# A change to a kernel

A Trainium2 kernel in raw Bass. Each change is traced through the code before it is run; then its result is given, and at the end why.

## The inputs

From the reference program:

~~~python
D_MODEL = 1024
BATCH = 1
SEQ = 1024
DEPTH = 1
MEM_LEN = 256
EXPAND = 2
D_MIX = EXPAND * D_MODEL
GLA_HEADS = 4
GLA_HEAD_K = 128
GLA_HEAD_V = 256
GLA_KEY_WIDTH = GLA_HEADS * GLA_HEAD_K
GLA_VAL_WIDTH = GLA_HEADS * GLA_HEAD_V
GLA_LOWRANK = 16
GLA_GATE_TAU = 16.0
HGRN_HEADS = 4
HGRN_HEAD_DIM = 128
HGRN_WIDTH = HGRN_HEADS * HGRN_HEAD_DIM
LB_FLOOR = 1e-30
XATTN_HEADS = 4
XATTN_HEAD_DIM = 128
XATTN_WIDTH = XATTN_HEADS * XATTN_HEAD_DIM
SPLIT_SIZES = (GLA_KEY_WIDTH, GLA_KEY_WIDTH, GLA_VAL_WIDTH, GLA_LOWRANK,
               HGRN_WIDTH, HGRN_WIDTH, HGRN_WIDTH,
               XATTN_WIDTH,
               D_MIX)
D_IN_PROJ = 6160
CHUNK = 16
NORM_EPS = 1e-6
GRID_W = 64
CTX_LEN = 256
N_MIXERS = 2
N_CONV_LAYERS = (DEPTH + N_MIXERS - 1) // N_MIXERS
N_DELTA_LAYERS = DEPTH // N_MIXERS
CONV_WIDTH = 31
DN_HEADS = 8
DN_HEAD_DIM = D_MODEL // DN_HEADS
DN_SHORT_CONV = 5
DN_CHUNK = 64
N_DIRS = 2
DN_QKV = 3 * D_MODEL
FFN_HIDDEN = 4 * D_MODEL
EPS = 1e-6
def setup_inputs(seed=0):
    out = dict(first_inputs(seed))
    for name, value in second_inputs(seed + 1).items():
        if name != "x":
            out[name + "_2"] = value
    return out
def setup_inputs(seed=0):
    import zlib
    import numpy as np
    out = dict(_drawn_inputs(seed))
    spreads = {}
    factors = {'gla_b_gate': 3.319,
     'norm1_g_2': 8.0,
     'norm2_g_2': 17.492,
     'final_g_2': 19.491,
     'conv_b_pw1_2': 8.0,
     'conv_b_dw_2': 8.0,
     'conv_ln_g_2': 23.051,
     'conv_ln_b_2': 23.63,
     'conv_b_pw2_2': 40.894}
    for name, (base, spread) in spreads.items():
        noise = np.random.default_rng([zlib.crc32(name.encode()), seed]).standard_normal(out[name].shape)
        drawn = base * np.exp(spread * noise) if base else spread * noise
        out[name] = __import__('jax').numpy.asarray(drawn.astype(out[name].dtype))
    for name, factor in factors.items():
        out[name] = (out[name] * factor).astype(out[name].dtype)
    return out
~~~

## The kernel

This version passes the check below. Parts that the changes do not touch are left out, as marked.

~~~python
from collections import Counter
from contextlib import ExitStack
import numpy as np
import concourse.bass as bass
from concourse import mybir
F32 = mybir.dt.float32
F32R = mybir.dt.float32r
U8 = mybir.dt.uint8
ALU = mybir.AluOpType
ACT = mybir.ActivationFunctionType
AXX = mybir.AxisListType.X
T = 1024
# ... lines 13 to 28 left out
NM_ = 5
# ... lines 30 to 41 left out
MOD_LATE = 5.0
NMOD = 5
TURN = 2.5
# ... lines 45 to 56 left out
def unit_plan():
    plan = [("glr",)]
    for h in range(4):
        plan += [("gq", h), ("gk", h), ("gv", h, 0), ("gv", h, 1)]
        if h == 0:
            plan += [("mk", i) for i in range(4)] + [("mv", i) for i in range(4)]
# ... lines 63 to 71 stand in the diff
    for h in range(2):
        for f in range(8):
            plan += [("pa", f, h), ("pg", f, h)]
    mlp = [[], []]
    for h in range(2):
        mlp[h] += [("w1", i, h) for i in range(GT)]
        for g in range(AHEAD_GROUPS):
            if g + 1 < AHEAD_GROUPS:
                mlp[h] += [("w1", (g + 1) * GT + i, h) for i in range(GT)]
            elif h:
# ... lines 82 to 107 left out
class Plan:
    def __init__(self):
        self.order, self.nth, self.kinds = [], {}, Counter()
# ... lines 111 to 113 left out
    def piece(self, kind, *a):
        for eng in ("dve", "pool"):
            model = "sq_add3" if kind == "sq_add" and a[0] == 3 else kind
            if model in COST[eng]:
                self.now[eng] = max(self.now[eng], 0 if kind in ("tap", "ptap") else self.now["pe"]) + COST[eng][model]
        self.kinds[kind] += 1
        self.nth[(kind,) + a] = self.kinds[kind]
        self.order.append((kind,) + a)
# ... lines 122 to 126 left out
def make_plan():
    P = Plan()
    piece, take = P.piece, P.take
    G, S, O = Ring([0, 1, 2]), Ring([3, 4]), Ring([6, 7])
    n_units = len(UNITS)
    loaded, split, ended = [4], [0], P.ended
    at_unit, put, window = [0], [], [3]
    now = P.now
    lanes = {"dve": [], "pool": []}
    ahead, pace = [AHEAD], [PASS]
    def u_split():
        q = split[0]
        while loaded[0] <= q:
# ... lines 140 to 146 left out
    def u_advance(j):
        while loaded[0] < min(n_units, j + NW) and loaded[0] - NW in ended:
            u_load()
        while split[0] < min(n_units, j + window[0], loaded[0]):
            u_split()
    def u_get(*kind):
        while put:
            ended[put.pop()] = ("put_back",)
        while is_ahead(UNITS[at_unit[0]]):
# ... lines 156 to 169 left out
    def later(us, work):
        due.append((now["pe"] + us, work))
        due.sort(key=lambda d: d[0])
    def after(us, *a):
        later(us, lambda: piece(*a))
    def next_due():
        due.pop(0)[1]()
    credit, rate, turn = [0.0, 0.0], [0.5, 0.0], [0]
    def tick(us):
        while due and now["pe"] >= due[0][0]:
            next_due()
        credit[0] += rate[0] * us
        while credit[0] >= 1.0 and (bg or bg2):
# ... lines 183 to 186 left out
        while credit[1] >= 1.0 and bg3:
            credit[1] -= step_in(bg3)
        now["pe"] += us
        for lane in lanes:
            while lanes[lane] and now[lane] < now["pe"] + ahead[0]:
# ... lines 192 to 212 left out
    def mixed_up_to(n):
        while len(bg) > n:
            step_in(bg)
    def crossed_up_to(n):
        while len(bg3) > n:
            step_in(bg3)
    def drain(upto=0):
        while bg3 and (bg or bg2):
# ... lines 221 to 223 left out
        while len(bg) > upto:
            step()
        while bg2 and not upto:
# ... lines 227 to 236 left out
    def project(kind, out, n, before=None):
# ... lines 238 to 307 left out
    while not R_done[0] or len(bg2) > 1:
# ... lines 309 to 314 left out
    def finish_later(n, hh):
        started[n >= 8, hh] += 1
        def rms():
            piece("rms", n, hh)
            later(LATER[1], scale)
        def scale():
            piece("scale", n, hh)
            later(LATER[2], turn)
        tiles = 2 if n < 4 else 1
        def turn():
            while P.kinds["turn_o"] - P.kinds["ot_store"] > 4 - tiles:
                next_due()
# ... lines 327 to 330 left out
            later(LATER[3], store)
# ... lines 332 to 334 left out
        later(LATER[0], rms)
    def osb_ready(n, hh):
        while fin_n[n >= 8, hh] < started[n >= 8, hh]:
            next_due()
        while n == 8 and fin_n[False, 1] < 4:
            if due:
                next_due()
            else:
                step_in(bg)
    def linear(n):
# ... lines 345 to 357 left out
        assert ("v_out", n if n < 4 else 4 + (n - 4) // 2, 3) in P.nth
# ... lines 359 to 398 left out
    def memory():
        while bg2:
# ... lines 401 to 445 left out
    def recurrent(n):
# ... lines 447 to 449 left out
        after(FORGET[0], "forget_sig", n, 1)
        def forget():
            piece("forget", n)
            later(FORGET[2], lambda: bg.append(linear(n)))
        later(FORGET[0] + FORGET[1], forget)
    recurrent(4)
    values(4, "hi", 0)
# ... lines 457 to 459 left out
    recurrent(6)
    values(5, "hi", 1)
    recurrent(7)
    rate[0], rate[1] = RATE[2], CROSS[1]
    queries(2)
# ... lines 465 to 471 stand in the diff
            gate_unit[e] = u_get("gate", e)
        name = ("mix", e, h)
        take(ring[0], *name)
        gemm("proj", gate_unit[e], (name,), 8)
        if h:
            u_done(gate_unit[e], "mix", e, 1)
    def mix_out(e, h, first=True):
# ... lines 479 to 486 stand in the diff
            mix_out(e, h)
    mod = {"n": 0, "done": None}
    def mod_sum(least=1):
        if mod["done"] is None:
            return
# ... lines 492 to 498 left out
    def mods(n):
        mod_sum()
        for i in range(mod["n"], min(96, mod["n"] + n)):
            piece("mod", i)
            if i + NMOD < 96:
                after(MOD_LATE, "mod_load", i + NMOD)
            if i % 8 == 7:
                mod_sum(0)
                mod["done"] = (i // 8, 0)
        mod["n"] = min(96, mod["n"] + n)
# ... lines 509 to 513 left out
    def add_sq(which, f, h):
# ... lines 515 to 520 left out
        P.square[which, f, h] = (i, sq["last"].get(i))
        sq["last"][i] = (which, f, h)
        piece("sq", which, f, h)
        if which == 3 and f < 7:
            after(2.5, "sq_add", which, f, h)
        elif not is_last_square(which, f):
# ... lines 527 to 552 left out
                    out_done(out, g, f, h, last)
                if h:
                    u_done(j, out, g, 2 * j2 + 1, 1)
            if h == 0:
                between()
    rate[0] = RATE[3]
# ... lines 559 to 582 stand in the diff
    P.before_mod = max((n for n in P.use if P.use[n][0] == 5), key=lambda n: P.use[n][1])
    for i in range(NMOD):
# ... lines 585 to 601 stand in the diff
    def modulated(which, h):
        for k in range(8):
            piece(which + "_mul", h, k)
            if k:
                piece(which + "_lo", h, k - 1)
            piece(which + "_hi", h, k)
# ... lines 608 to 622 left out
    for g in range(NG):
        if g < NG - 1:
            for j2 in range(4):
                out_pair("wo", "wo_out", g, j2, None)
                mods(NMOD)
        else:
            mods(96)
            mod_sum(0)
            piece("w1_col")
# ... lines 632 to 640 stand in the diff
    up_free = [True] * 10
    pace[0], window[0] = 0.2275, NW
    co_done, hurry = {}, [False]
    rate[0] = 1.0
    def conv_dve(f, h):
# ... lines 646 to 666 left out
    def together(kinds, names):
        js = [u_get(*kind) for kind in kinds]
# ... lines 669 to 684 left out
    def means(h):
        take(S, "mean", h)
        left = list(range(8))
        while left:
# ... lines 689 to 695 left out
    def until(us):
        while now["pe"] < us and not hurry[0]:
# ... lines 698 to 730 left out
    for h in range(2):
        for f in range(8):
            while not up_free[(8 * h + f) % 10]:
# ... lines 734 to 755 left out
    def beside(work, taps):
        for n, _ in enumerate(work):
# ... lines 758 to 761 left out
    while not all((f, 0) in co_done for f in range(8)):
        lanes_step()
    hurry[0] = True
    while bg:
# ... lines 766 to 837 left out
    while not all((f, 1) in co_done for f in range(8)):
# ... lines 839 to 877 left out
    for b, name in P.before_conv.items():
        P.after_conv |= {n for n in P.use if P.use[n] == (b, P.use[name][1] + 1)}
    return P
# ... lines 881 to 889 left out
    def wait_ge(self, sem, count):
        if self.seen.get(id(sem), 0) < count:
            self.eng.wait_ge(sem, count)
            self.seen[id(sem)] = count
def build_program(nc, wall, wmod, xT, memT, vecs, gup, ident_d, masks_d, out, oscr, parts):
    es = ExitStack()
    with es:
# ... lines 897 to 899 left out
        def at(name, cols, dt, off):
            assert off + cols * size[dt] <= END, (name, off + cols * size[dt] - END)
            return nc.alloc_sbuf_tensor_at(name, [128, cols], dt, offset=off)
# ... lines 903 to 906 left out
        P = make_plan()
        nth, use, ended = P.nth, P.use, P.ended
        sig = Signals(nc, es)
# ... lines 910 to 912 left out
        K4 = 4096
        hb0 = base[0]
        HB = take("HB", 2 * 8 * T, F32R)
        WH = take("WH", NW * 1024, F32R)
        wl0 = base[0]
        WL = take("WL", NW * 1024, F32R)
        RAW = at("RAW", NW * 1024, F32, wl0)
# ... lines 920 to 925 left out
        res0 = base[0]
# ... lines 927 to 937 left out
        def cut(x, h):
            return x[:, h * 512:(h + 1) * 512]
# ... lines 940 to 958 left out
        xsq = [at(f"p0sq{i}", 1024, F32, x0 + i * K4) for i in (1, 2, 4, 5)]
        xacc = at("p0acc", 1024, F32, x0 + 3 * K4)
        dg0 = at("p0dg", 1024, F32, x0 + 4 * K4)
        macc, mdg = (at(f"mem{i}", 256, F32, x0 + 8 * K4 + i * 1024) for i in range(2))
        msq, mtm = ([at(f"mem{n}{i}", 256, F32, o + i * 1024) for i in range(2)]
                    for n, o in (("sq", x0 + 6 * K4), ("tm", x0 + 8 * K4 + 2048)))
        mraw = at("mraw", 8 * 256, F32, x0 + 9 * K4)
        mhl = [at("mhi", 8 * 256, F32R, x0 + 11 * K4), at("mlo", 8 * 256, F32R, x0 + 15 * K4)]
        mst = at("mst", 448, F32, x0 + 17 * K4)
        gupt = at("gupt", 512, F32, x0 + 17 * K4 + 2048)
        XQ = [at("XQ0", 1024, F32, x0 + 8 * K4), at("XQ1", 1024, F32, x0 + 16 * K4 + 2048)]
        o = x0 + K4
        KT_ = at("KT", 1024, F32, o)
        VB = [at(f"VB{i}", 2048, F32, o + (1 + 2 * i) * K4) for i in range(2)]
        ST = at("ST", 768, F32, o + 5 * K4)
        GLR = at("GLR", 1024, F32, o + 6 * K4)
        DUMP = at("DUMP", 256, F32, x0 + 18 * K4)
# ... lines 976 to 978 left out
        MK = at("MK", 1024, F32, o + 4 * K4)
        MV = at("MV", 1024, F32, o + 5 * K4)
        PP = at("PP", 768, F32, o + 6 * K4)
        PT = at("PT", 512, F32, o + 6 * K4 + 3072)
        sets = [[at(f"set{i}{n}", 1024, F32, res0 + (3 * i + a) * K4) for a, n in enumerate("qkg")] for i in range(2)]
        TB = at("TB", 1024, F32, res0 + 6 * K4)
        AB = at("AB", 1024, F32, res0 + 7 * K4)
# ... lines 986 to 993 left out
        def sums_of(n):
            return (R1, R2) if n >= 8 else (SS, RS)
        def decay(n, l, hh):
            if l == 0:
                return half(sets[n % 2][2], hh)
# ... lines 999 to 1006 stand in the diff
        MRAW = at("MODRAW", NMOD * 512, F32, xo + 14 * K4 + 4096)
        ACC = {1: at("ACC1", 1024, F32, xo + 2 * K4), 2: at("ACC2", 1024, F32, xo + 3 * K4)}
        SQ = {1: [at(f"SQP{i}", 512, F32, xo + i * 2048) for i in range(4)]}
        SQ[2] = SQ[1]
        DG = at("DG", 1024, F32, xo + 14 * K4)
        TM = [at(f"TM{i}", 512, F32, xo + 6 * K4 + i * 2048) for i in range(4)]
# ... lines 1013 to 1015 left out
        CO = [[at(f"CO{f}", 512, F32, x0 + (2 + f) * K2) for f in range(8)],
              [at(f"COB{f}", 512, F32, x0 + 18 * K2 + (8 + f) % 10 * UPW * 4 if f not in BY_POOL[1] else
                  x0 + 21 * K2 + 10 * UPW * 4 if f == BY_POOL[1][0] else hb0 + (8 + f) * K4 + K2) for f in range(8)]]
        YT = [[at(f"YT{h}{i}", 512, F32, (x0 + (10 + i) * K2, hb0 + (4 + i) * K4 + K2)[h]) for i in range(4)] for h in range(2)]
        LNDG = [at(f"LNDG{h}", 512, F32, (x0 + 14 * K2, hb0 + 3 * K4 + K2)[h]) for h in range(2)]
# ... lines 1021 to 1023 left out
        PR = [at(f"PR{i}", 512, F32, o) for i, o in enumerate((x0 + 18 * K2 + 10 * UPW * 4, x0 + 19 * K2 + 10 * UPW * 4,
                                                              x0 + 15 * K2, hb0 + K2, hb0 + K4 + K2,
# ... lines 1026 to 1032 left out
        def acc_of(which, h):
            return BANKS[use["acc3", h][0]] if which == 3 else cut(ACC[which], h)
# ... lines 1035 to 1042 left out
        FIN = [at(f"FIN{i}", 1024, F32, hb0 + i * K4) for i in range(8)]
# ... lines 1044 to 1048 left out
        for q, u in enumerate(UNITS):
            kind = "parts" if is_split(u) else "raw"
            at_slot[kind, q % NW] += 1
            (parts_n if is_split(u) else raw_n)[q] = at_slot[kind, q % NW]
        back_n = {q: 1 + sum(is_ahead(UNITS[p]) for p in range(q % NW, q, NW)) for q, u in enumerate(UNITS) if is_ahead(u)}
        back_of = {u[1:]: q for q, u in enumerate(UNITS) if is_ahead(u)}
        def generation(j):
            return {"pa": 1, "pg": 1, "pw2": 2, "w1": 3}.get(UNITS[j][0], 0)
        ot_n = {}
# ... lines 1058 to 1063 stand in the diff
        fin_n = {p[1:]: i for i, p in enumerate(p for p in P.order if p[0] == "rms")}
        def wait_full(w, *name):
            b, i = use[name]
            w.wait_ge(full[b], i)
        def wait_taken(w, *name):
            b, i = use[name]
            w.wait_ge(taken[b], i)
        def wait_unit_read(w, q):
# ... lines 1072 to 1074 left out
            elif name[0] == "mv_end" and name[1] < 3:
# ... lines 1076 to 1081 left out
        def pe_program(pe):
            w = Waits(pe)
            def start(name, first=True):
# ... lines 1085 to 1087 left out
                if name in P.after_conv:
                    w.wait_ge(sig["taps_end"], P.kinds["taps_end"])
# ... lines 1090 to 1110 left out
            def proj(j, k, nk, names):
                hi, lo = weights(j)
                ks = slice(k * 128, k * 128 + 128)
                gen = generation(j)
                for n, (a, part) in enumerate(((hi, 0), (hi, 1), (lo, 0))):
# ... lines 1116 to 1145 left out
            def mk(h, k, j):
                bank, done = start(("mk_out", h), k == 0)
                hi, lo = weights(j)
                w.wait_ge(sig["m_lo"], k + 1)
                for n, (a, part) in enumerate(((hi, 0), (hi, 1), (lo, 0))):
# ... lines 1151 to 1156 left out
            def mv(k, m, j):
                bank, done = start(("mv_out", m), k == 0)
                hi, lo = weights(j)
                w.wait_ge(sig["m_lo"], k + 1)
                for n, (part, b) in enumerate(((0, hi), (1, hi), (0, lo))):
# ... lines 1162 to 1167 left out
                elif k % 2 and m:
                    i.then_inc(sig["mv_unit"], 1)
            def values(v, hf, tl, k, j):
                bank, done = start(("v_out", v, hf), tl == 0 and k == 0)
                hi, lo = weights(j)
                t = 2 * hf + tl
                for n, (part, b) in enumerate(((0, hi), (1, hi), (0, lo))):
# ... lines 1175 to 1268 left out
            def pairs(j, k, f, names, rhs, wait_rhs):
                hi, lo = weights(j)
                ks = slice(k * 256 + f % 2 * 128, k * 256 + f % 2 * 128 + 128)
                for n, (a, part) in enumerate(((hi, 0), (hi, 1), (lo, 0))):
# ... lines 1273 to 1281 left out
            def wo(j, k, nk, names, g, f):
                e = 4 * g + k
                def wait_mix(part, h):
                    w.wait_ge(sig["mix_lo" if part else "mix_hi"], nth["mix", e, h])
                pairs(j, k, f, names, lambda part, h: cut(MX[e % NM_][part], h), wait_mix)
# ... lines 1287 to 1313 left out
            def all_sums(which, h):
# ... lines 1315 to 1321 left out
                for n, src in enumerate((acc, SQ[which][P.square[which, 7, h][0]][:, :])):
# ... lines 1323 to 1336 left out
            def n1_row(h):
                row(("n1_row", h), cut(DG, h), "n1_row")
            def n3_row(h):
                row(("n3_row", h), DG3[h][:, :], "n3_row")
            def n4_row(h):
                row(("n4_row", h), cut(DG4, h), "n4_row")
# ... lines 1343 to 1359 left out
            work = dict(proj=proj, x_sum=x_sum, x_row=x_row, m_sum=m_sum, m_row=m_row, mk=mk, mv=mv, values=values,
                        gate_up=gate_up, diag=diag, level=level, turn_k=turn_k, chunk=chunk, turn_o=turn_o,
                        x_score=x_score, x_turn=x_turn, x_value=x_value, wo=wo, w2=w2, mod_sum=mod_sum, n1_sum=n1_sum,
# ... lines 1363 to 1367 left out
            for kind, *a in P.order:
                if kind in work:
                    work[kind](*a)
        def wait_out_product(w):
            wait_full(w, "wo_out", 3, 7, 1)
            w.wait_ge(sig["mix_m"], nth["mix", 15, 1])
            w.wait_ge(sig["mix_lo"], nth["mix", 15, 1])
# ... lines 1375 to 1380 left out
        def wait_conv_over(w):
            w.wait_ge(sig["taps_end"], P.kinds["taps_end"])
            w.wait_ge(sig["ptap"], P.kinds["ptap"])
# ... lines 1384 to 1390 left out
        def set_free(w, n):
            if n < 2:
                wait_x_done(w)
            elif n < 8:
                wait_full(w, "o", n - 2, 7)
            elif n < 10:
# ... lines 1397 to 1413 left out
        osq_n = {p[1:]: i + 1 for i, p in enumerate(p for p in P.order if p[0] in ("chunk", "x_value"))}
        added, add_n, n = {}, {}, 0
        for p in P.order:
# ... lines 1417 to 1420 left out
        pool_taps = [p[1:] for p in P.order if p[0] == "ptap"]
        product_of, had = [], {}
        for n, (f, h, k) in enumerate(pool_taps):
# ... lines 1424 to 1427 left out
        def square_ready(w, which, f, h):
            if which < 3:
                wait_taken(w, "wo_out", 3, f, h)
                w.wait_ge(sig["mix_m"], nth["mix", 15, 1])
                w.wait_ge(sig["mix_lo"], nth["mix", 15, 1])
            elif which == 3:
# ... lines 1434 to 1441 left out
        def act_program(ac):
# ... lines 1443 to 1459 left out
            def x_row(h):
                b, i = use["x_row", h]
                wait_full(w, "x_row", h)
                copy(cut(R, h), BANKS[b]).then_inc(taken[b], 1)
# ... lines 1464 to 1482 left out
            def mv_out(m):
                b, i = use["mv_out", m]
                wait_full(w, "mv_out", m)
                copy(cut(MV, m), BANKS[b]).then_inc(taken[b], 1)
            def gate_up(h, hf):
# ... lines 1488 to 1490 left out
                ac.activation(cut(sets[h % 2][2], hf), BANKS[b], ACT.Abs, bias=vcol("b_gate", h)).then_inc(sig["gate_abs"], 1)
# ... lines 1492 to 1571 left out
            def silu_c():
                ac.activation(sc, vcols("c", 8), ACT.Silu).then_inc(sig["silu_c"], 1)
            def mod_load(i):
                if i < NMOD:
                    wait_mixers_done(w)
                else:
# ... lines 1578 to 1584 stand in the diff
                if e >= NM_:
                    wait_full(w, "wo_out", (e - NM_) // 4, 7, 1)
                elif e >= 2:
                    wait_mixers_done(w)
                elif e:
                    wait_full(w, "x_score", 10, 7)
                copy(cut(MX[m][0], h), cut(ga, h)).then_inc(sig["mix_hi"], 1)
# ... lines 1592 to 1600 left out
            def sq(which, f, h):
                square_ready(w, which, f, h)
                i, before = P.square[which, f, h]
                if before is not None and is_last_square(*before[:2]):
                    wait_full(w, f"n{before[0]}_sum", before[2])
                elif before is not None:
# ... lines 1607 to 1609 left out
            def m1_hi(h, k):
# ... lines 1611 to 1614 left out
                wait_full(w, "mix", 15, 1)
# ... lines 1616 to 1627 left out
            def glu(f, h):
# ... lines 1629 to 1631 left out
                if n < 2:
                    w.wait_ge(sig["mix_m"], nth["mix", 15, 1])
# ... lines 1634 to 1704 left out
            work = dict(x_hi_lo=x_hi_lo, split=split, x_square=x_square, x_row=x_row, m_square=m_square, m_tile=m_tile,
                        mk_out=mk_out, mv_out=mv_out, gate_up=gate_up, gate_log=gate_log, gate_exp=gate_exp, v_out=v_out,
                        bounds=bounds, forget_sig=forget_sig, turn_k=turn_k, chunk=chunk, turn_o=turn_o, x_score=x_score,
                        x_turn=x_turn, x_value=x_value, silu_c=silu_c, mod_load=mod_load, mix=mix, sq_first=sq_first, sq=sq, m1_hi=m1_hi,
# ... lines 1709 to 1713 left out
            for kind, *a in P.order:
                if kind in work:
                    work[kind](*a)
        def dve_program(dv):
            w = Waits(dv)
            def tt(o, a, b, op):
                return dv.tensor_tensor(o, a, b, op)
# ... lines 1721 to 1728 left out
            def x_hi_lo(k):
                w.wait_ge(sig["x_hi"], k + 1)
                w.wait_ge(sig[f"d_x{k}"], 16)
                stt(hb(1, k), xr[k], vcol("norm_w", k), hb(0, k).bitcast(F32), ALU.mult, ALU.subtract).then_inc(sig["x_lo"], 1)
            def x_square(k):
                w.wait_ge(sig["d_vec"], 16)
                if k:
# ... lines 1736 to 1738 left out
                    tt(xacc[:, :], xacc[:, :], xsq[(k - 1) % 4][:, :], ALU.add).then_inc(sig["x_add"], 1)
# ... lines 1740 to 1745 left out
            def x_diag():
                w.wait_ge(sig["d_ident"], 16)
                w.wait_ge(sig["x_pow"], 1)
                tt(*spread_of(dg0[:, :], xr_r, 8), ALU.mult).then_inc(sig["x_diag"], 1)
            def m_square():
                for k in range(1, 8):
# ... lines 1752 to 1754 left out
                    tt(macc[:, :], macc[:, :], msq[k % 2][:, :], ALU.add).then_inc(sig["m_add"], 1)
            def m_sum():
                mean_plus_eps(mr, ("m_sum",), slice(0, 2), D)
            def m_diag():
                w.wait_ge(sig["m_pow"], 1)
                tt(*spread_of(mdg[:, :], mr, 2), ALU.mult).then_inc(sig["m_diag"], 1)
            def m_tile(k):
# ... lines 1762 to 1770 left out
                tt(mhl[1][:, ks], tm, mhl[0][:, ks].bitcast(F32), ALU.subtract).then_inc(sig["m_lo"], 1)
            def glr(h):
# ... lines 1773 to 1776 left out
                tt(cut(GLR[0:16, :], h), BANKS[b][0:16, :], cut(R[0:16, :], h), ALU.mult).then_inc(taken[b], 1)
            def scaled(name, n, hf, which, scale):
# ... lines 1779 to 1782 left out
                o = cut(XQ[n % 2] if n >= 8 else sets[n % 2][which], hf)
                if scale == 1.0:
                    tt(o, BANKS[b], cut(R, hf), ALU.mult).then_inc(taken[b], 1)
                else:
                    stt(o, BANKS[b], scale, cut(R, hf), ALU.mult, ALU.mult).then_inc(taken[b], 1)
# ... lines 1788 to 1797 left out
            def gate_sub(h, hf):
                b, i = use["gate_up", h, hf]
                g = cut(sets[h % 2][2], hf)
                w.wait_ge(sig["gate_min"], 2 * h + hf + 1)
                w.wait_ge(sig["gate_ln"], h + 1)
                tt(g, BANKS[b], g, ALU.subtract).then_inc(taken[b], 1)
            def bounds():
                lb_ = vcols("lb", 4)
                tt(ex, lb_, lb_, ALU.subtract).then_inc(sig["lb0"], 1)
# ... lines 1807 to 1809 left out
                tt(pr, pr, ex, ALU.mult).then_inc(sig["lb"], 1)
                w.wait_ge(sig["lb"], 2)
                tt(ex, pr, pr, ALU.subtract).then_inc(sig["lb"], 1)
# ... lines 1813 to 1822 left out
            def diag(n, hh):
# ... lines 1824 to 1830 left out
                tt(half(q, hh), half(q, hh), half(g, hh), ALU.mult).then_inc(sig["diag_q"], 1)
                tt(half(AB, hh).rearrange("p (c n) -> p c n", c=4), BANKS[b].rearrange("p (c n) -> p c n", c=4),
                   ident[:, :].unsqueeze(1).to_broadcast([128, 4, 128]), ALU.mult).then_inc(taken[b], 1)
            def level(n, l, hh):
# ... lines 1835 to 1848 left out
                tt(qv, qv, d[:, :, 0:1].to_broadcast([128, nb, H]), ALU.mult)
                tt(kv, kv, d[:, :, 1:2].to_broadcast([128, nb, H]), ALU.mult).then_inc(sig["level_k"], 1)
                tt(decay(n, l + 1, hh).unsqueeze(2), d[:, :, 0:1], d[:, :, 1:2], ALU.mult).then_inc(sig["level_t"], 1)
# ... lines 1852 to 1884 left out
            def x_score(n, t):
                b, i = use["x_score", n, t]
                wait_full(w, "x_score", n, t)
                if n > 8:
                    wait_taken(w, "x_score", n - 1, t)
                dv.tensor_reduce(NM[:, t:t + 1], BANKS[b][:, 0:256], AXX, ALU.min).then_inc(sig["x_min"], 1)
                wait_taken(w, "x_score", n, t)
# ... lines 1892 to 1908 stand in the diff
                w.wait_ge(sig[f"d_mod{i % NMOD}"], 16 * (i // NMOD + 1))
                if i:
                    w.wait_ge(sig["mod"], i)
                if k == 0:
                    w.wait_ge(sig["silu_c"], 1)
                    if c == 0:
                        wait_taken(w, *P.before_mod)
                    ts(acc, src, sc[:, 0:1], None, ALU.mult).then_inc(sig["mod"], 1)
                elif k < 7:
# ... lines 1918 to 1924 left out
            def mod_sum(c):
# ... lines 1926 to 1928 left out
                tt(modcol[:, cs], BANKS[b][:, 0:4], vcols("b_mod", 48)[:, cs], ALU.add).then_inc(taken[b], 1)
            def wo_out(g, f, h):
# ... lines 1931 to 1936 left out
                tt(rh(f, h), rh(f, h), BANKS[b], ALU.add).then_inc(taken[b], 1)
            def sq_add(which, f, h):
                i, before = P.square[which, f, h]
# ... lines 1940 to 1944 left out
                if leaves_psum(which, f):
                    if h:
                        wait_full(w, "n3_sum", 0)
                    tt(ACC[3][:, :], acc, SQ[which][i][:, :], ALU.add).then_inc(taken[use["acc3", h][0]], 1)
                else:
                    tt(acc, acc, SQ[which][i][:, :], ALU.add).then_inc(sig["sq_add"], 1)
            def w1_col():
# ... lines 1952 to 1954 left out
                tt(A1, A1, vcols("n1", 8), ALU.mult).then_inc(sig["w1_col"], 1)
                w.wait_ge(sig["w1_col"], 2)
                tt(W1, A1, vcols("fin_w", 8), ALU.mult).then_inc(sig["w1_col"], 1)
            def n1_sum(h):
                mean_plus_eps(hs(R1, h), ("n1_sum", h), slice(4 * h, 4 * h + 4), D)
                w.wait_ge(sig["n1_pow"], 2 * h + 1)
                tt(hs(RR, h), hs(R1, h), hs(R1, h), ALU.mult).then_inc(sig["n1_rr"], 1)
# ... lines 1962 to 1964 left out
                tt(hs(R2, h), hs(RR, h), BANKS[b][:, 4 * h:4 * h + 4], ALU.mult).then_inc(taken[b], 1)
# ... lines 1966 to 1968 left out
                tt(hs(RR, h), hs(R1, h), hs(R2, h), ALU.mult).then_inc(sig["n1_rr"], 1)
            def n1_row(h):
# ... lines 1971 to 1973 left out
                tt(*spread_of(cut(DG, h), hs(RR, h), 4), ALU.mult).then_inc(sig["n1_row"], 1)
# ... lines 1975 to 1986 left out
            def m1_lo(h, k):
                w.wait_ge(sig["m1_hi"], nth["m1_hi", h, k])
                stt(hb(1, k, h), TM[(8 * h + k) % 4][:, :], modcol[:, k:k + 1], hb(0, k, h).bitcast(F32), ALU.add,
                    ALU.subtract).then_inc(sig["m1_lo"], 1)
# ... lines 1991 to 1997 left out
            def m2_lo(h, k):
                w.wait_ge(sig["m2_hi"], nth["m2_hi", h, k])
                stt(hb(1, k, h), TN[h][k % 2][:, :], modcol[:, 24 + k:25 + k], hb(0, k, h).bitcast(F32), ALU.add,
                    ALU.subtract).then_inc(sig["m2_lo"], 1)
# ... lines 2002 to 2012 left out
            def tap_(f, h, k):
# ... lines 2014 to 2017 left out
                if k < 2:
                    if n <= 2:
                        wait_taken(w, *P.before_conv[4 + k])
                        w.wait_ge(sig["mod"], 96)
                    elif k == 0:
# ... lines 2023 to 2039 left out
            def taps_end(f, h):
                co = CO[h][f][:, :]
                w.wait_ge(sig["tap"], nth["tap", f, h, TAPS - 1])
                tt(co, co, BANKS[5], ALU.add).then_inc(sig["taps_end"], 1)
            def r1_dg(h):
# ... lines 2045 to 2048 left out
                tt(*spread_of(DGR[:, :], hs(R1, h), 4), ALU.mult).then_inc(sig["r1_dg"], 1)
# ... lines 2050 to 2064 left out
            def ln_r(h):
# ... lines 2066 to 2073 left out
                tt(*spread_of(LNDG[h][:, :], hs(RV, h), 4), ALU.mult).then_inc(sig["ln_r"], 1)
            def z_mul(h, f):
# ... lines 2076 to 2079 left out
                tt(c, c, BANKS[b], ALU.mult).then_inc(taken[b] if f == 7 else sig["z_mul"], 1)
            def z_lo(h, f):
                w.wait_ge(sig["z_hi"], nth["z_hi", h, f])
                wait_product(w, h)
                tt(hb(1, f, h), CO[h][f][:, :], hb(0, f, h).bitcast(F32), ALU.subtract).then_inc(sig["z_lo"], 1)
            def gbv():
                wait_mod(w, 4, 5)
                tt(GBV, modcol[:, 16:24], vcols("b_pw2", 8), ALU.mult).then_inc(sig["gbv"], 1)
            def a2():
# ... lines 2089 to 2091 left out
                tt(A2, A2, vcols("n2", 8), ALU.mult).then_inc(sig["a2"], 1)
# ... lines 2093 to 2100 left out
            def n3_row(h):
                w.wait_ge(sig["n3_pow"], h + 1)
                w.wait_ge(sig["z_lo"], 8 * h + 8)
                tt(*spread_of(DG3[h][:, :], hs(R3, h), 4), ALU.mult).then_inc(sig["n3_row"], 1)
            def hid_lo(i, h):
# ... lines 2106 to 2110 left out
                tt(HID[i % NH][1][h][:, :], BANKS[b], HID[i % NH][0][h][:, :].bitcast(F32), ALU.subtract).then_inc(taken[b], 1)
# ... lines 2112 to 2122 left out
            def n4_row(h):
                w.wait_ge(sig["n4_pow"], h + 1)
                wait_full(w, "hid", 4 * HG - 1, 1)
                tt(*spread_of(cut(DG4, h), hs(R4, h), 4), ALU.mult).then_inc(sig["n4_row"], 1)
# ... lines 2127 to 2132 left out
            work = dict(x_hi_lo=x_hi_lo, x_square=x_square, mask=mask, x_sum=x_sum, x_diag=x_diag, m_square=m_square,
                        m_sum=m_sum, m_diag=m_diag, m_tile=m_tile, glr=glr, q_out=q_out, k_out=k_out, f_out=f_out,
                        gate_up=gate_up, gate_sub=gate_sub, bounds=bounds, forget=forget, diag=diag, level=level,
                        chunk=chunk, rms=rms, scale=scale, x_score=x_score, mix_r=mix_r, mix=mix, mod=mod, mod_sum=mod_sum,
# ... lines 2137 to 2141 left out
            for kind, *a in P.order:
                if kind in work:
                    work[kind](*a)
        def pool_program(po):
            w = Waits(po)
            def root(o, made):
                n = o.shape[1]
                po.tensor_tensor(o, o, mhalf[:, 0:n], ALU.pow).then_inc(sig[made], 1)
            def split(q):
                raw, hi, lo = RAW[:, slot(q)], WH[:, slot(q)], WL[:, slot(q)]
# ... lines 2152 to 2155 left out
                po.tensor_tensor(lo, raw, hi.bitcast(F32), ALU.subtract).then_inc(sig[f"w_lo{q % NW}"], 1)
# ... lines 2157 to 2160 left out
                wait_taken(w, "m_sum")
                root(mr, "m_pow")
            def rms(n, hh):
                w.wait_ge(sig["rms"], nth["rms", n, hh])
                root(hs(sums_of(n)[1], hh), "rms_pow")
# ... lines 2166 to 2172 stand in the diff
                w.wait_ge(sig["n1_b"], h + 1)
                root(hs(R2, h), "n1_pow")
            def pads(late):
                wait_out_product(w)
                if late:
                    wait_full(w, "n1_row", 1)
                for up in (UP[8:] if late else UP[:8]):
                    po.memset(seg(up[:, :])[:, :, 0:PAD], 0.0)
                    i = po.memset(seg(up[:, :])[:, :, PAD + SEG:SEGP], 0.0)
                i.then_inc(sig["pads"], 1)
            def ptap(f, h, k):
# ... lines 2184 to 2190 left out
                po.tensor_tensor(co, co, product_of[n][0][:, :], ALU.add).then_inc(sig["ptap"], 1)
# ... lines 2192 to 2200 left out
            work = dict(split=split, x_sum=x_sum, m_sum=m_sum, rms=rms, mix=mix,
                        n1_sum=n1_sum, pads=pads, ptap=ptap, ln_r=ln_r, n3_sum=n3_sum, n4_sum=n4_sum)
            po.memset(ones[:, :], 1.0).then_inc(sig["ones"], 1)
            po.memset(mhalf, -0.5).then_inc(sig["mhalf"], 1)
            w.wait_ge(sig["mhalf"], 1)
            for kind, *a in P.order:
                if kind in work:
                    work[kind](*a)
        def sp_program(sp):
            w = Waits(sp)
            def load_x(k):
                sp.dma_start(xr[k], xT[:, k, :]).then_inc(sig[f"d_x{k}"], 16)
            def load(q):
                if q >= NW:
                    wait_unit_read(w, q - NW)
                if is_split(UNITS[q]):
# ... lines 2217 to 2220 left out
                    sp.dma_start(WH[:, slot(q)].bitcast(F32), parts[n, 0, :, :]).then_inc(sig[f"d_hi{q % NW}"], 16)
                    sp.dma_start(WL[:, slot(q)].bitcast(F32), parts[n, 1, :, :]).then_inc(sig[f"d_lo{q % NW}"], 16)
                else:
                    sp.dma_start(RAW[:, slot(q)], wall[WALL.index(contents(UNITS[q])), :, :]).then_inc(sig[f"d_raw{q % NW}"], 16)
            def put_back(q):
                n = AHEAD_UNITS.index(contents(UNITS[q]))
                w.wait_ge(sig[f"w_hi{q % NW}"], raw_n[q])
                sp.dma_start(parts[n, 0, :, :], WH[:, slot(q)].bitcast(F32)).then_inc(sig[f"d_back{q % NW}"], 16)
                w.wait_ge(sig[f"w_lo{q % NW}"], raw_n[q])
                sp.dma_start(parts[n, 1, :, :], WL[:, slot(q)].bitcast(F32)).then_inc(sig[f"d_back{q % NW}"], 16)
            def ot_store(n, hh, f):
                m = ot_n[n, hh, f]
                e = 2 * n + f if n < 4 else 4 + n
                wait_taken(w, "turn_o", n, hh, f)
                sp.dma_start(oscr[e, :, hh * 512:(hh + 1) * 512], OT[m % 4][:, :]).then_inc(sig[f"d_ot{m % 4}"], 16)
            def oi_load(e):
# ... lines 2237 to 2247 stand in the diff
                    wait_taken(w, "n4_row", h)
                else:
                    w.wait_ge(sig["final"], 7 * h + k + 1)
                sp.dma_start(out[k * 128:(k + 1) * 128, h * 512:(h + 1) * 512], rh(k, h)).then_inc(sig["d_out"], 16)
            work = dict(load=load, put_back=put_back, ot_store=ot_store, oi_load=oi_load, res_load=res_load, final=final)
            load_x(0)
            sp.dma_start(vec[:, 0:8], vecs[:, 0:8]).then_inc(sig["d_nw"], 16)
# ... lines 2255 to 2258 left out
            sp.dma_start(vec[:, 8:NV], vecs[:, 8:NV]).then_inc(sig["d_vec"], 16)
            sp.dma_start(ident[:, :], ident_d).then_inc(sig["d_ident"], 16)
            load(2)
            sp.dma_start(mraw[:, :], memT).then_inc(sig["d_mem"], 16)
            sp.dma_start(mst[:, :], masks_d).then_inc(sig["d_mask"], 16)
            sp.dma_start(gupt[0:16, :], gup).then_inc(sig["d_gup"], 16)
            load(3)
            for kind, *a in P.order:
# ... lines 2267 to 2285 left out
def lay_out(inputs):
# ... lines 2287 to 2291 left out
    at = 0
    for n, c in (("gq", 512), ("gk", 512), ("gv", 1024), ("glr", 16), ("hq", 512), ("hf", 512), ("hi", 512),
                 ("xq", 512), ("gate", 2048)):
# ... lines 2295 to 2299 left out
    for i, u in enumerate(WALL):
# ... lines 2301 to 2303 left out
        elif n == "mv":
            t = cols(kv, 512, 512, 2 * u[1], 2)
        elif n == "glr":
            wall[i].reshape(128, 8, 128)[:, :, 0:16] = cols(w_in, OFF["glr"], 16)
            continue
        elif n in ("gv", "hi"):
            t = cols(w_in, OFF[n] + u[1] * 256, 256, 4 * u[2], 4)
        elif n in OFF:
            t = cols(w_in, OFF[n] + u[1] * 128, 128)
        elif n == "wo":
            t = cols(w_out, u[2] * 256, 256, 4 * u[1], 4)
        elif n == "pa":
            t = cols(pw1, u[1] * 128, 128)
        elif n == "pg":
            t = cols(pw1, 1024 + u[1] * 128, 128)
        elif n == "pw2":
            t = cols(pw2, u[1] * 128, 128)
        elif n == "w1":
            t = cols(w1, u[1] * 128, 128)
        elif n == "w2":
# ... lines 2324 to 2348 left out
def kernel(**inputs):
# ... lines 2350 to 2355 left out
    oscr = nc.dram_tensor("oscr", (16, 128, T), F32, kind="Internal").ap()
    parts = nc.dram_tensor("parts", (len(AHEAD_UNITS), 2, 128, 1024), F32, kind="Internal").ap()
    build_program(nc, *aps, out, oscr, parts)
    r = run_bass_kernel_spmd(nc, [arrays], core_ids=[0])
    return np.ascontiguousarray(r.results[0]["outT"].T)[None]
~~~

## The check

Each version is built for the chip and then run in the instruction-level simulator with its race detector on. The run must end, and the outputs must be finite and agree with the reference within bounds. A version can fail by a data race, a semaphore race, a deadlock, NaN or inf, wrong values, a read of memory that it has not written, or a refusal by the build. The simulator fills memory that was never written with NaN and refuses most reads of bytes that still belong to an earlier tile.

## Change 1, to the kernel above

~~~diff
--- before.py
+++ after.py
@@ -63,9 +63,9 @@
     plan += [("hq", 0), ("hf", 0), ("hi", 0, 0), ("hi", 0, 1), ("xq", 0), ("hq", 1), ("hf", 1), ("xq", 1)]
     plan += [("hq", 2), ("hf", 2), ("hi", 1, 0), ("hi", 1, 1), ("hq", 3), ("hf", 3), ("xq", 2), ("xq", 3)]
     ahead = [("ahead", kind, f) for f in range(8) for kind in ("pa", "pg")]
-    stage = [("gate", e) for e in range(5)]
+    stage = [("gate", e) for e in range(6)]
     for g in range(NG):
-        stage += [("wo", g, j) for j in range(4)] + [("gate", e) for e in range(4 * g + 5, min(4 * g + 9, 16))]
+        stage += [("wo", g, j) for j in range(4)] + [("gate", e) for e in range(4 * g + 6, min(4 * g + 10, 16))]
     for n, u in enumerate(stage):
         plan += [u] + (ahead[n // 2:n // 2 + 1] if n % 2 == 0 and n // 2 < 15 else [ahead[15]] if n == 1 else [])
     assert all(u in plan for u in ahead)
@@ -465,7 +465,7 @@
     queries(3)
     ring, gate_unit = [G], {}
     def oi_load(e):
-        if e < 16:
+        if 4 <= e < 16:
             piece("oi_load", e)
     def gate_product(e, h):
         if h == 0:
@@ -479,8 +479,10 @@
         if first:
             piece("mix_r", e, h)
         piece("mix", e, h)
-        if h and e + 2 < 16:
-            after(MOD_LATE, "oi_load", e + 2)
+        if h and e >= 4:
+            later(MOD_LATE, lambda: oi_load(e + 2))
+        elif h and e < 2:
+            later(MOD_LATE, lambda: oi_load(e + 4))
     def mixed(e):
         for h in range(2):
             gate_product(e, h)
@@ -559,24 +561,22 @@
     for h in range(2):
         gate_product(0, h)
     mixed_up_to(0)
-    oi_load(0)
-    oi_load(1)
+    for i in range(4):
+        piece("oi_load", i)
     gate_product(1, 0)
     for e, h in ((0, 0), (0, 1), (1, 0)):
         piece("mix_r", e, h)
     gate_product(1, 1)
     piece("mix_r", 1, 1)
-    for h in range(2):
-        gate_product(2, h)
+    for e, h in ((2, 0), (2, 1), (3, 0)):
+        gate_product(e, h)
+        piece("mix_r", e, h)
     crossed_up_to(0)
     piece("silu_c")
-    for n, (e, h) in enumerate(((0, 0), (0, 1), (1, 0), (1, 1))):
-        later(TURN * n, lambda e=e, h=h: mix_out(e, h, False))
-    later(3 * TURN, lambda: piece("mix_r", 2, 0))
-    gate_product(3, 0)
-    while P.kinds["mix_r"] < 5:
-        next_due()
+    for n in range(8):
+        later(TURN * n, lambda n=n: mix_out(n // 2, n % 2, False))
     gate_product(3, 1)
+    piece("mix_r", 3, 1)
     drain()
     while sum(fin_n.values()) < sum(started.values()) or P.kinds["ot_store"] < P.kinds["turn_o"] or P.kinds["mix"] < 4:
         next_due()
@@ -585,17 +585,18 @@
         piece("mod_load", i)
     for f in range(8):
         after(4.0 * f, "res_load", f)
-    piece("mix_r", 2, 1)
     for h in range(2):
-        mix_out(2, h, False)
-    piece("mix_r", 3, 0)
-    gate_product(4, 0)
-    for h in range(2):
-        mix_out(3, h, h > 0)
-    mix_out(4, 0)
-    gate_product(4, 1)
-    mix_out(4, 1)
+        gate_product(4, h)
+        piece("mix_r", 4, h)
+    gate_product(5, 0)
+    while P.kinds["mix"] < 8:
+        next_due()
+    piece("mix_r", 5, 0)
+    mix_out(4, 0, False)
     mods(NMOD)
+    gate_product(5, 1)
+    piece("mix_r", 5, 1)
+    mix_out(4, 1, False)
     B = Ring([0, 1, 2, 3, 4])
     ring[0] = B
     S = O
@@ -632,9 +633,18 @@
             out_pair("wo", "wo_out", g, 0, (1, 2))
             rate[0] = 1.0
             out_halves("wo", "wo_out", g, (1, 2), lambda: bg.append(between_blocks(0)))
-        for e in range(4 * g + 5, min(4 * g + 9, 16)):
-            mixed(e)
-            mods(NMOD)
+        for e in range(4 * g + 5, min(4 * g + 10, 16)):
+            if e == 4 * g + 5:
+                for h in range(2):
+                    mix_out(e, h, False)
+            elif e < 4 * g + 9:
+                mixed(e)
+                mods(NMOD)
+            else:
+                for h in range(2):
+                    gate_product(e, h)
+                    piece("mix_r", e, h)
+                mods(NMOD)
     drain()
     P.before_conv = {b: max((n for n in P.use if P.use[n][0] == b), key=lambda n: P.use[n][1]) for b in (4, 5)}
     B = Ring([0, 1, 2, 3])
@@ -999,8 +1009,8 @@
             o = 512 * hh + sum(256 >> i for i in range(l - 1))
             return TB[:, o:o + (256 >> (l - 1))]
         xo = x0 + K4
-        GA = [at(f"GA{i}", 1024, F32, xo + i * K4) for i in range(2)]
-        OI = [at(f"OI{i}", 1024, F32, xo + (2 + i) * K4) for i in range(2)]
+        GA = [at(f"GA{i}", 1024, F32, (xo + i * K4, res0 + (4 + i) * K4)[i > 1]) for i in range(4)]
+        OI = [at(f"OI{i}", 1024, F32, (xo + (2 + i) * K4, res0 + (2 + i) * K4)[i > 1]) for i in range(4)]
         MX = [(at(f"MXH{i}", 1024, F32R, xo + (4 + 2 * i) * K4), at(f"MXL{i}", 1024, F32R, xo + (5 + 2 * i) * K4))
               for i in range(NM_)]
         MACC = [at(f"MACC{i}", 512, F32, xo + 14 * K4 + i * 2048) for i in range(2)]
@@ -1058,6 +1068,12 @@
         for p in P.order:
             if p[0] == "turn_o":
                 ot_n[p[1:]] = len(ot_n)
+        def mix_buf(e):
+            return e if e < 4 else e % 2
+        def mix_last(e):
+            return e - 4 if e < 6 else e - 2
+        def oi_n(e):
+            return 1 if e < 4 else e // 2
         def e_tiles(e):
             n, f = (e // 2, e % 2) if e < 8 else (e - 4, 0)
             return [(n, hh, f) for hh in range(2)]
@@ -1578,7 +1594,7 @@
                     w.wait_ge(sig["mod"], i - NMOD + 1)
                 ac.dma_start(MRAW[:, i % NMOD * 512:i % NMOD * 512 + 512], wmod[i, :, :]).then_inc(sig[f"d_mod{i % NMOD}"], 16)
             def mix(e, h):
-                ga, m = GA[e % 2], e % NM_
+                ga, m = GA[mix_buf(e)], e % NM_
                 wait_taken(w, "mix", e, h)
                 ac.activation(cut(ga, h), cut(ga, h), ACT.Silu).then_inc(sig["mix_silu"], 1)
                 w.wait_ge(sig["mix_m"], nth["mix", e, h])
@@ -1892,17 +1908,17 @@
                 dv.reciprocal(SE[:, t:t + 1], SE[:, t:t + 1]).then_inc(sig["x_rcp"], 1)
             def mix_r(e, h):
                 b, i = use["mix", e, h]
-                ga = cut(GA[e % 2], h)
+                ga = cut(GA[mix_buf(e)], h)
                 wait_full(w, "mix", e, h)
                 wait_full(w, "o", 7, 7)
-                if e >= 2:
-                    w.wait_ge(sig["mix_lo"], nth["mix", e - 2, 1])
+                if e >= 4:
+                    w.wait_ge(sig["mix_lo"], nth["mix", mix_last(e), 1])
                 tt(ga, BANKS[b], cut(R, h), ALU.mult).then_inc(taken[b], 1)
             def mix(e, h):
-                ga = cut(GA[e % 2], h)
+                ga = cut(GA[mix_buf(e)], h)
                 w.wait_ge(sig["mix_silu"], nth["mix", e, h])
-                w.wait_ge(sig[f"d_oi{e % 2}"], 16 * (e // 2 + 1))
-                tt(ga, ga, cut(OI[e % 2], h), ALU.mult).then_inc(sig["mix_m"], 1)
+                w.wait_ge(sig[f"d_oi{mix_buf(e)}"], 16 * oi_n(e))
+                tt(ga, ga, cut(OI[mix_buf(e)], h), ALU.mult).then_inc(sig["mix_m"], 1)
             def mod(i):
                 c, k = i // 8, i % 8
                 acc, src = BANKS[5], MRAW[:, i % NMOD * 512:i % NMOD * 512 + 512]
@@ -2166,7 +2182,7 @@
             def mix(e, h):
                 hi, lo = MX[e % NM_]
                 w.wait_ge(sig["mix_hi"], nth["mix", e, h])
-                po.tensor_tensor(cut(lo, h), cut(GA[e % 2], h), cut(hi, h).bitcast(F32), ALU.subtract).then_inc(sig["mix_lo"], 1)
+                po.tensor_tensor(cut(lo, h), cut(GA[mix_buf(e)], h), cut(hi, h).bitcast(F32), ALU.subtract).then_inc(sig["mix_lo"], 1)
             def n1_sum(h):
                 wait_taken(w, "n1_sum", h)
                 root(hs(R1, h), "n1_pow")
@@ -2237,11 +2253,15 @@
                 for t in e_tiles(e):
                     w.wait_ge(sig[f"d_ot{ot_n[t] % 4}"], 16 * (ot_n[t] // 4 + 1))
                 wait_full(w, "o", 7, 7)
-                if e >= 2:
-                    w.wait_ge(sig["mix_m"], nth["mix", e - 2, 1])
-                sp.dma_start(OI[e % 2][:, :], oscr[e, :, :]).then_inc(sig[f"d_oi{e % 2}"], 16)
+                if e >= 4:
+                    w.wait_ge(sig["mix_m"], nth["mix", mix_last(e), 1])
+                sp.dma_start(OI[mix_buf(e)][:, :], oscr[e, :, :]).then_inc(sig[f"d_oi{mix_buf(e)}"], 16)
             def res_load(f):
                 wait_mixers_done(w)
+                if f >= 6:
+                    w.wait_ge(sig["mix_lo"], nth["mix", f - 4, 1])
+                elif f >= 4:
+                    w.wait_ge(sig["mix_m"], nth["mix", f - 2, 1])
                 load_x(f)
             def final(h, k):
                 if k == 7:
~~~

### Trace

1. Hunks in order.
 - Unit plan: six gates lead; group g then brings gates 4g+6 to 4g+9.
 - `oi_load` filter and `mix_out`: loads 4 and 5 follow mixes 0 and 1; load e+2 follows e>=4.
 - Middle of the plan: loads 0..3 together, gate products 2 and 3 with `mix_r` at once, eight timed `mix_out`, then gates 4 and 5.
 - Group loop: e=4g+5 only finishes; e=4g+9 only starts.
 - Buffers: `GA`, `OI` grow from two to four, with 2 and 3 inside the `res0` region.
 - Helpers `mix_buf`, `mix_last`, `oi_n`, used by ACT, DVE, Pool and SP; new waits in `res_load`; new semaphores `d_oi2`, `d_oi3`.

2. Addresses. `(xo + i * K4, res0 + (4 + i) * K4)[i > 1]` gives GA2 = res0+6·K4 and GA3 = res0+7·K4: exactly `TB` and `AB`. `OI` gives OI2 = res0+4·K4 and OI3 = res0+5·K4: the k and g tiles of `sets[1]`. No SBUF is added, and all four are F32 [128, 1024].

3. Do the old tenants still live when GA2, GA3, OI2 and OI3 are first written? `sets[1]` serves odd n below 8, so n=7 is last; n>=8 takes `XQ`. `oi_load` has `wait_full(w, "o", 7, 7)`, and so does `mix_r`. The last output product of head 7 consumes results of the levels, the diagonal and the decays. `TB` and `AB` are written by DVE itself in `level` and `diag`; `mix_r` is on DVE. The bodies of `chunk` are left out, so a stray reader after that product cannot be excluded. The printed cross-attention code names `XQ`, `NM`, `SE` and banks, not these four tiles. The old GA0 and OI0 took `KT` and `VB` on this same event. No race appears in print.

4. The next tenant is the residual: `rh(f, h)` appears to share `res0` with the `xr[f]` rows. If row f is at res0+f·K4, row 4 is OI2, row 5 OI3, row 6 GA2, row 7 GA3. The waits: f=4 takes `mix_m` of f-2=2, f=5 of 3; f=6 takes `mix_lo` of f-4=2, f=7 of 3. OI2's only reader is the DVE multiply that increments `mix_m`. GA2 is read by ACT's hi copy and then Pool's subtraction; Pool waits `mix_hi` before incrementing `mix_lo`. Each wait uses half 1, the later half. The row/buffer pairs match the readers.

5. Counts. Buffer 0 holds e = 0, 4, 6, 8, 10, 12, 14, and buffer 1 holds 1, 5, 7, ..., 15. `oi_n(4)`=2 gives 32, the second load of d_oi0; `oi_n(6)`=3 gives 48; `oi_n(14)`=7 gives 112, the seventh. Buffers 2 and 3 load once and wait 16. `mix_last`: 4→0, 5→1, 6→4, 15→13, each the previous tenant. A new load waits for the old tenant's `mix_m`, which follows the DVE wait on the old load, so two loads never share a semaphore in flight. The Trainium skill's DMA page says only the full 16 per transfer means landed; these thresholds are full multiples.

6. Is every load issued, and once? The direct pieces are 0..3. Mixes 0 and 1 bring 4 and 5; mixes 2 and 3 bring none; mixes 4..13 bring 6..15; 16 and 17 are filtered. The lambdas capture `e` as a parameter of `mix_out`, so no late binding bites.

7. Is each load before its `mix` in the plan? Mix 0's second half is due 2.5 µs after `silu_c`, so load 4 comes around 7.5; mix 3's second half is due at 17.5, and `while P.kinds["mix"] < 8` pops past it before mix 4. Load 7 follows mix 5 by 5 µs, with all of `mixed(6)` and a gate product of 7 between. Load 15 follows mix 13, with `mixed(14)` between. A gate product half is 24 matmuls of 512 columns, roughly 5 µs by the skill's 216 ns gap, so two halves exceed the delay.

8. Order of gates and `MX`. Group 0: e=5 finishes, 6, 7, 8 are whole, 9 starts. Group 1: 9 finishes, 10, 11, 12, then 13 starts. Group 2: 13 finishes, then 14, 15. Group 3: empty range. Units are fetched 0..5, wo0, 6..9, wo1, 10..13, wo2, 14, 15, wo3: equal to `stage`, whose length stays 32. `MX` slot e%5: mix 5 waits for group 0, mix 9 waits `(9-5)//4`=1, and both are placed after those groups. wo1 needs mixes 4..7, available by then; wo3 needs 12..15, also available.

9. Early starts. `mix_r` for 9 overwrites GA1 and waits `mix_lo` of 7, an earlier piece. `mix_r` 4 waits mix 0, whose piece is forced by the `mix < 4` loop. `mix_r(5,0)` waits mix 1. For `mix_r(3,1)`, its `mix` is due at 17.5 µs while one gate half passes first, so it precedes. The three G banks rotate: each product's bank is freed by a `mix_r` planned immediately after it.

10. Can SP hang at `res_load`? It is due 16, 20, 24 and 28 µs after a point later than `silu_c`; mixes 2 and 3 are due at 12.5 and 17.5 after `silu_c`, so their pieces precede. The loads 2 and 3 they need are earlier still on SP. Every printed wait here points backwards in the plan.

11. Can ACT hang? Mix 2 now may be placed before the loop that finishes the last `turn_o`, yet its copy has `elif e >= 2: wait_mixers_done(w)`. If that helper waited on a piece placed later on ACT, this would be a deadlock. Its body and the `LATER` values are left out. `crossed_up_to(0)` has emitted all `x_score`, `x_turn` and `x_value` pieces before `silu_c`, and mix 2 is due 10 µs after it, so a wait on those products points backwards. This stays the open risk.

12. Loads 0..3 wait on `d_ot` for n = 0 and 1 only, whose stores are far earlier than the last heads, so moving loads 2 and 3 earlier puts no SP wait ahead of its own store. Squares reuse GA0 and GA1 only after `mix_m` and `mix_lo` of 15, still the last mix. Arithmetic and operands are unchanged.

13. Forecast: a pass. The riskiest new access is the residual load over GA2/GA3 and OI2/OI3, closed by the `mix_lo` and `mix_m` waits in `res_load`. What remains is a hang through the unseen body of `wait_mixers_done`, or an unseen late reader of the four tiles.

Verdict before the run: it passes the check (chance of passing: 77 in 100).

### Result

The version passed the check. It also gave the right result on a Trainium2 chip.

## Why change 1 passed

A near version deadlocked:

~~~text
DeadlockException: Deadlock detected!
simulate(): machine quiescent with 25 timeline(s) still parked — deadlock:
  Core 0: DVE waits for ACT, ACT waits for DVE.
  Core 0: DVE is stuck at I-15971 (EventSemaphore, just before kernel.py:1738): d_mod0 (Sem205) is 96 and must be >= 112. ACT I-12503 (DMACopy, kernel.py:1595) would add 16, but comes 2 instructions after I-12499, where ACT is stuck; 13 more instructions would add to it.
  Core 0: ACT is stuck at I-12499 (Activation, kernel.py:1599): taken1 (Sem109) is 33 and must be >= 34. DVE I-15987 (TensorTensor, kernel.p
~~~

From that version to this one:

~~~diff
--- before.py
+++ after.py
@@ -598,5 +598,4 @@
     piece("mix_r", 5, 1)
     mix_out(4, 1, False)
-    mods(NMOD)
     B = Ring([0, 1, 2, 3, 4])
     ring[0] = B
@@ -641,9 +640,10 @@
             elif e < 4 * g + 9:
                 mixed(e)
+                mods(NMOD)
             else:
                 for h in range(2):
                     gate_product(e, h)
                     piece("mix_r", e, h)
-            mods(NMOD)
+                mods(NMOD)
     drain()
     P.before_conv = {b: max((n for n in P.use if P.use[n][0] == b), key=lambda n: P.use[n][1]) for b in (4, 5)}
~~~

The place that could break is the pacing of `mods`, not the new buffers. `mods` issues `piece("mod", i)` at once but sets `mod_load` i + 5 due only 5 µs of planned PE time later, and `mods` itself never pops due work. Each engine follows `P.order`; ACT and DVE are strict FIFO per the Trainium skill.

In the near version the outdented `mods(NMOD)` also ran in the `e == 4 * g + 5` branch. That branch holds only `mix_out`, so no gate or output matmul is planned after the `mods` of the last `out_pair`. With the call after `mix_out(4, 1, False)`, the batches are 0–4, 5–9, then 10–29 in group 0's four pairs, then 30–34 at e = 5. Mod 30 uses slot 0 and needs 16·(30//5+1) = 112; the message shows 96. Its load stands on ACT two instructions behind an Activation waiting on `taken1`, which a later DVE TensorTensor would raise: likely Silu in `mix(6, 0)` against `mix_r(6, 0)`.

Here `mods` follows `mixed(e)` or the `gate_product` pair, so gate matmuls pass first. Batch 25–29 comes after `mixed(6)`. A safe rule, from the code: each `mod_load` precedes its `mod` in the plan; one placed later hangs when ACT first meets a wait on DVE work behind that `mod`. Dropping the early call shifts the numbering; not run alone.

The trace in hindsight. The forecast was right, but the risk that broke the near version was never examined: step 1 omits the `mods` calls, and no step checks a mod load against its `mod`. Step 13 calls the residual load the riskiest access; the known failure lay in `mods`.

Step 9 is false in "each product's bank is freed by a mix_r planned immediately after it": products (0,0), (0,1) and (1,0) are all planned before their three `mix_r`; three G banks suffice.

Steps 5, 6, 8 and 12 recount correctly. Step 4 rests on an assumed row layout, steps 3 and 11 on left-out bodies, and step 12's "far earlier" is a guess. The pass settles the doubt about `wait_mixers_done` and found no late reader of the four tiles.

To carry over. When a schedule change moves or adds calls that issue work whose loads become due only after planned time, check that enough planned time passes between consecutive calls for each load to be queued before its consumer.
